# Transformer layer with stick-breaking attention, convolution, memory attention and feed-forward block

A Trainium2 kernel in Tile, and a series of changes to it. Each change is traced through the code, then its result is given.

The kernel splits the fp32 operands of its products into a high and a low `F32R` part and forms the projections with three matmuls per term in `mm3`. A `Stream` object interleaves the projection units with generators for attention, cross-attention and decode: each unit yields its PE cost, and timed events fire between the yields. `manual_schedule` keeps the tensor engine in the order in which the code emits its instructions, while Tile orders the other engines by data and slots. Small PSUM work shares the single `f` slot of `ps_1`; `vproj` keeps that slot for `ps[8]` across several row tiles and takes `"f"` out of `S_.done` meanwhile, so that callers which ask for `"f"` wait. Most projection outputs pass through six `sm` slots and decode data through three `kv` slots, with DRAM scratch between phases.

## The inputs

The reference program's inputs, by name, type and shape:

~~~text
x_prompt: float32 [1, 1024, 1024]
x_sample: float32 [8, 1, 1024]
mem_prompt: float32 [1, 256, 1024]
cache_k_pages: float32 [1, 160, 128, 8, 64]
cache_v_pages: float32 [1, 160, 128, 8, 64]
page_table: int32 [8, 16]
cache_mem_k: float32 [1, 8, 256, 4, 128]
cache_mem_v: float32 [1, 8, 256, 4, 128]
state_conv: float32 [1, 8, 2, 512]
g_mix_pre: float32 [1, 1024]
w_in: float32 [1, 1024, 3584]
b_sb: float32 [1, 8]
w_conv: float32 [1, 3, 512]
g_mem: float32 [1, 1024]
w_mem_kv: float32 [1, 1024, 1024]
w_gate: float32 [1, 1024, 3072]
b_gate: float32 [1, 3072]
w_sb_o: float32 [1, 512, 1024]
w_conv_o: float32 [1, 512, 1024]
w_xa_o: float32 [1, 512, 1024]
w_o: float32 [1, 1024, 1024]
g_mix_post: float32 [1, 1024]
g_ffn_pre: float32 [1, 1024]
w_up: float32 [1, 1024, 4096]
w_down: float32 [1, 4096, 1024]
g_ffn_post: float32 [1, 1024]
~~~

## The kernel

This version passes the check below. Parts that the changes do not touch are left out, as marked.

~~~python
import heapq
from contextlib import ExitStack
import concourse.bass as bass
import concourse.tile as tile
from concourse import mybir
from concourse.masks import make_identity
F32 = mybir.dt.float32
F32R = mybir.dt.float32r
BF16 = mybir.dt.bfloat16
I32 = mybir.dt.int32
AF = mybir.ActivationFunctionType
ALU = mybir.AluOpType
AX = mybir.AxisListType
PSUM = bass.MemoryType.PSUM
DRAM = bass.MemoryType.DRAM
P = 128
D = 1024
KT = D // P
S = 1024
NB = 8
NT = S + NB
CHUNKS = ((0, 384), (384, 384), (768, 264))
NC = len(CHUNKS)
TILES = [[(o, min(P, n - o)) for o in range(0, n, P)] for _, n in CHUNKS]
DFF = 4096
NMEM = 256
NPG = 16
EPS = 1e-6
XSC = 128.0 ** -0.5
NEG = -2.0 ** 100
G_POST, G_PRE, G_FFN, B_GATE, W_CONV, G_MIX, G_MEM = 0, 8, 16, 24, 48, 60, 68
def body(ctx, tc, I, O):
# ... lines 33 to 57 left out
    def pool(stack, name, bufs=1, **kw):
        return stack.enter_context(tc.tile_pool(name=name, bufs=bufs, reuse_waits="tile", **kw))
    nc.scalar.preload_act_table_set("natural_log_exp_and_others")
    dram = ctx.enter_context(tc.tile_pool(name="dram", bufs=1, space=DRAM))
    yscr = dram.tile([12, P, NT], F32, name="yscr")
    lgscr = dram.tile([24, P, NT], F32, name="lgscr")
    hscr = [dram.tile([P, KT, n], F32, name=f"hscr{c}") for c, (_, n) in enumerate(CHUNKS)]
    qscr = dram.tile([2, NB, 512], F32, name="qscr")
    dscr = dram.tile([2, NB, 512], F32, name="dscr")
    qhl = dram.tile([8, 2, 64, S], F32, name="qhl")
    khl = dram.tile([2, 8, 64, S], F32, name="khl")
    vscr = dram.tile([8, P, 8, P], F32, name="vscr")
    xqs = dram.tile([4, P, 2, S], F32, name="xqs")
    mkscr = dram.tile([4, P, 2, NMEM], F32, name="mkscr")
    mvscr = dram.tile([4, P, 2, 2, P], F32, name="mvscr")
    const = ctx.enter_context(tc.tile_pool(name="const", bufs=1))
    act = ctx.enter_context(tc.tile_pool(name="act", bufs=1))
    wp = ctx.enter_context(tc.tile_pool(name="wp", bufs=2))
    ident = const.tile([P, P], F32, name="ident")
    make_identity(nc, ident)
    identb = const.tile([P, P], BF16, name="identb")
    make_identity(nc, identb)
    maskb = const.tile([P, P], BF16, name="maskb")
# ... lines 81 to 83 left out
    ones_r = const.tile([P, P], F32R, name="ones_r")
    nc.vector.memset(ones_r.bitcast(F32), 1.0)
    eps = const.tile([P, 1], F32, name="eps")
    nc.vector.memset(eps, EPS)
    zero = const.tile([P, 1], F32, name="zero")
    nc.vector.memset(zero, 0.0)
    vecs = const.tile([P, 96], F32, name="vecs")
    bsb = const.tile([P, 8], F32, name="bsb")
    stT = const.tile([P, 4, 16], F32, name="stT")
    ptab = const.tile([1, NB * NPG], I32, name="ptab")
    def tok_rows(p, s, t0, rows):
        return p[t0:t0 + rows] if t0 < S else s[t0 - S:t0 - S + rows]
    def split(hi, lo, src, scale=None):
        if scale is None:
            nc.scalar.copy(out=hi, in_=src)
            nc.vector.tensor_tensor(out=lo, in0=src, in1=hi.bitcast(F32), op=ALU.subtract)
        else:
            nc.scalar.mul(out=hi, in_=src, mul=scale)
            nc.vector.scalar_tensor_tensor(out=lo, in0=src, scalar=scale, in1=hi.bitcast(F32),
                                           op0=ALU.mult, op1=ALU.subtract)
    def weights(src, pl=None, tag="w"):
        pl = pl or wp
        kt, n = src.shape[1], src.shape[2]
        assert kt * n == 1024
        raw = pl.tile([P, kt, n], F32, name=tag + "r")
        hi = pl.tile([P, kt, n], F32R, name=tag + "h")
        lo = pl.tile([P, kt, n], F32R, name=tag + "l")
        nc.sync.dma_start(out=raw, in_=src)
        split(hi, lo, raw)
        return hi, lo
    def wview(w, c0, n, k0=0, k1=None):
        return w.rearrange("(k p) n -> p k n", p=P)[:, k0:k1, c0:c0 + n]
    def mm3(ps, lh, ll, rh, rl, first, last):
        nc.tensor.matmul(out=ps, lhsT=lh, rhs=rh, start=first, stop=False)
        nc.tensor.matmul(out=ps, lhsT=lh, rhs=rl, start=False, stop=False)
        nc.tensor.matmul(out=ps, lhsT=ll, rhs=rh, start=False, stop=last)
    def act_tiles():
        return ([act.tile([P, KT, n], F32R, name=f"xh{c}") for c, (_, n) in enumerate(CHUNKS)],
                [act.tile([P, KT, n], F32R, name=f"xl{c}") for c, (_, n) in enumerate(CHUNKS)])
    def newton(r, v, t):
        nc.vector.tensor_tensor(out=t, in0=r, in1=r, op=ALU.mult)
        nc.vector.tensor_tensor(out=t, in0=t, in1=v, op=ALU.mult)
        nc.vector.tensor_scalar(out=t, in0=t, scalar1=-0.5, scalar2=1.5, op0=ALU.mult, op1=ALU.add)
        nc.vector.tensor_tensor(out=r, in0=r, in1=t, op=ALU.mult)
    class Stream:
        def __init__(self):
            self.t, self.seq, self.events, self.units, self.done = 0.0, 0, [], [], {"f"}
            self.cur = None
        def at(self, dt, fn):
            heapq.heappush(self.events, (self.t + dt, self.seq, fn))
            self.seq += 1
        def when(self, name, fn):
            if name in self.done:
                fn()
            else:
                self.at(1000, lambda: self.when(name, fn))
        def spawn(self, gen, dt=0.0):
            def step():
                try:
                    d = next(gen)
                except StopIteration:
                    return
                if isinstance(d, str):
                    self.when(d, step)
                else:
                    self.at(d, step)
            self.at(dt, step)
        def add(self, name, wfn, body):
            self.units.append((name, wfn, body))
        def _unit(self):
            if self.cur is None:
                if not self.units:
                    return None
                name, wfn, body = self.units.pop(0)
                wv = self.pre if self.pre is not None else wfn()
                self.pre = None
                self.cur = (name, body(wv, self._next))
            return self.cur
        pre = None
        def _next(self):
            if self.units and self.pre is None and self.units[0][1] is not None:
                self.pre = self.units[0][1]()
        def _fire(self):
            while self.events and self.events[0][0] <= self.t:
                heapq.heappop(self.events)[2]()
        def run(self, stop=None):
            while True:
                self._fire()
                if stop is not None and stop():
                    return
                u = self._unit()
# ... lines 175 to 184 left out
        def until(self, name):
            self.run(lambda: name in self.done)
    S_ = Stream()
    def cost(n):
        return 3 * n / 2.4
    def gemm(pp, xh, xl, evac, tag="g", order=range(NC)):
        def body(wv, nxt):
            nxt()
            for c in order:
                c0, cn = CHUNKS[c]
                ps = pp.tile([P, 512], F32, name=tag)[:, :cn]
                for k in range(KT):
                    mm3(ps, wv[0][:, k], wv[1][:, k], xh[c][:, k], xl[c][:, k], k == 0, k == KT - 1)
                    yield cost(cn)
                evac(c, slice(c0, c0 + cn), ps)
        return body
    LOW = 40000
    def low():
        return tc.high_priority(offset=-LOW)
    pe_order = ctx.enter_context(tc.manual_schedule(engines={nc.tensor.engine}))
    xh, xl = act_tiles()
    pab = ExitStack()
    pg = pool(pab, "ps_g", 2, space=PSUM)
    pf = ExitStack()
    sp_ = pool(pf, "fill", 6)
    patt = ExitStack()
    pz = pool(patt, "ps_z", 3, space=PSUM)
    p1 = pool(patt, "ps_1", 1, space=PSUM)
    dp = pool(patt, "dec", 1)
    kvp = pool(patt, "kv", 3)
    z = dp.tile([P, NPG, NB * 8], F32, name="z")
    w = dp.tile([P, NPG, NB * 8], F32, name="w")
    xs = dp.tile([P, 2, NB * 4], F32, name="xs")
    xw = dp.tile([P, 2, NB * 4], F32, name="xw")
    def small(shape, dt=F32, name="sm"):
        return sp_.tile(shape, dt, name=name, tag="sm")
# ... lines 221 to 223 left out
    def norm_rows(src, rows):
        xt = np_.tile([P, D], F32, name="xt", bufs=6)
        nc.sync.dma_start(out=xt[:rows], in_=src)
        junk = np_.tile([P, D], F32, name="junk", bufs=1)
        ss = np_.tile([P, 3], F32, name="ss", bufs=6)[:rows]
# ... lines 229 to 236 left out
    def norm_col(tiles, gcol, dh, dl, k):
        n = sum(r for _, r in tiles)
        zt = pz.tile([P, 512], F32, name="z")
# ... lines 240 to 249 left out
    vrow = np1.tile([96, P], F32, name="vrow")
# ... lines 251 to 259 left out
    vps = p1.tile([P, 4, P], F32, name="f")
    nc.tensor.transpose(out=vps[:, 0, :96], in_=vrow, identity=ident[:96, :96])
    nc.vector.tensor_copy(out=vecs, in_=vps[:, 0, :96])
    memh = np1.tile([P, KT, NMEM], F32R, name="memh")
    meml = np1.tile([P, KT, NMEM], F32R, name="meml")
    for k in range(KT):
        norm_col(mem_rows, G_MEM, memh, meml, k)
    def norm_x():
# ... lines 268 to 274 left out
        stt = np1.tile([16, 512], F32, name="stt")
# ... lines 276 to 278 left out
        pt = p1.tile([P, 4, P], F32, name="f")
# ... lines 280 to 282 left out
    def mem_k(h):
        def body(wv, nxt):
            nxt()
            ps = pg.tile([P, 512], F32, name="g")[:, :NMEM]
            for k in range(KT):
                mm3(ps, wv[0][:, k], wv[1][:, k], memh[:, k], meml[:, k], k == 0, k == KT - 1)
                yield cost(NMEM)
            kf = np_.tile([P, NMEM], F32, name="mkf")
            nc.scalar.copy(out=kf, in_=ps)
            mk = np_.tile([P, 2, NMEM], F32R, name="mk")
            split(mk[:, 0], mk[:, 1], kf)
            nc.sync.dma_start(out=mkscr[h], in_=mk.bitcast(F32))
            def late():
                pt = p1.tile([P, 4, P], F32, name="f")
                for t in range(2):
                    nc.tensor.transpose(out=pt[:, t], in_=kf[:, t * P:t * P + P], identity=ident)
                ko = np_.tile([P, 2, P], F32, name="mko")
                nc.vector.tensor_copy(out=ko, in_=pt[:, :2])
                nc.sync.dma_start(out=mk_prompt[:, h * P:(h + 1) * P].rearrange("(t p) d -> p t d", p=P), in_=ko)
            S_.at(1800, lambda: S_.when("f", late))
        return body
    mvps = {}
    def mem_v(hp, k0):
        def body(wv, nxt):
            nxt()
            if k0 == 0:
                mvps[hp] = [pg.tile([P, 512], F32, name="g")[:, :256] for t in range(2)]
            for k in range(4):
                for t in range(2):
                    ts = slice(t * P, t * P + P)
                    mm3(mvps[hp][t], memh[:, k0 + k, ts], meml[:, k0 + k, ts], wv[0][:, k], wv[1][:, k],
                        k0 + k == 0, k0 + k == KT - 1)
                    yield cost(256)
            if k0 == 0:
                return
            for t in range(2):
                vo = np_.tile([P, 256], F32, name="mvo")
                nc.scalar.copy(out=vo, in_=mvps[hp][t])
                nc.sync.dma_start(out=mv_prompt[t * P:t * P + P, hp * 256:hp * 256 + 256], in_=vo)
                mv = np_.tile([P, 2, 256], F32R, name="mv")
                split(mv[:, 0], mv[:, 1], vo)
                for i in range(2):
                    nc.sync.dma_start(out=mvscr[2 * hp:2 * hp + 2, :, i, t].rearrange("h p c -> p h c"),
                                      in_=mv[:, i].bitcast(F32).rearrange("p (h c) -> p h c", h=2))
        return body
    def rows_out(src, dst):
        pt = p1.tile([P, 4, P], F32, name="f")
        nc.tensor.transpose(out=pt[:NB, 0], in_=src, identity=ident)
        r = small([NB, P], name="ro")
        nc.vector.tensor_copy(out=r, in_=pt[:NB, 0])
        nc.sync.dma_start(out=dst, in_=r)
    def qproj(pr):
        def ev(c, cs, ps):
            ts = slice(cs.start, min(cs.stop, S))
            n = ts.stop - ts.start
            qh, ql = small([P, 384], F32R, "qh")[:, :n], small([P, 384], F32R, "ql")[:, :n]
            split(qh, ql, ps[:, :n], 0.125)
            for i, t in enumerate((qh, ql)):
                nc.sync.dma_start(out=qhl[2 * pr:2 * pr + 2, i, :, ts], in_=t.bitcast(F32))
            if cs.stop > S:
                qd = small([P, NB], name="qd")
                nc.scalar.mul(out=qd, in_=ps[:, n:], mul=0.125)
                S_.at(2500, lambda: S_.when("f", lambda: rows_out(qd, qscr[0, :, P * pr:P * pr + P])))
        return gemm(pg, xh, xl, ev, order=(2, 0, 1))
    def kproj(pr):
        def ev(c, cs, ps):
            ts = slice(cs.start, min(cs.stop, S))
            n = ts.stop - ts.start
            kf = small([P, 384], name="kf")[:, :cs.stop - cs.start]
            nc.scalar.copy(out=kf, in_=ps)
            kh, kl = small([P, 384], F32R, "kh")[:, :n], small([P, 384], F32R, "kl")[:, :n]
            split(kh, kl, kf[:, :n])
            for i, t in enumerate((kh, kl)):
                nc.sync.dma_start(out=khl[i, 2 * pr:2 * pr + 2, :, ts], in_=t.bitcast(F32))
            def late():
                pt = p1.tile([P, 4, P], F32, name="f")
                ko = small([P, 3, P], name="ko")
                for i, (o, rows) in enumerate(TILES[c]):
                    nc.tensor.transpose(out=pt[:rows, i], in_=kf[:, o:o + rows], identity=ident)
                m = n // P
                nc.vector.tensor_copy(out=ko[:, :m], in_=pt[:, :m])
                kc = slice(P * pr, P * pr + P)
                nc.sync.dma_start(out=k_prompt[ts, kc].rearrange("(t p) d -> p t d", p=P), in_=ko[:, :m])
                if m < len(TILES[c]):
                    nc.vector.tensor_copy(out=ko[:NB, m], in_=pt[:NB, m])
                    nc.sync.dma_start(out=k_sample[:, kc], in_=ko[:NB, m])
            S_.at(2500, lambda: S_.when("f", late))
        return gemm(pg, xh, xl, ev, order=(2, 0, 1))
    def vproj(half):
        cs = slice(half * 256, half * 256 + 256)
        def body(wv, nxt):
            wv, wb = wv
            nxt()
            ps = {}
            def acc(t, k0):
                c, o = t // 3, (t % 3) * P
                rows = P if t < 8 else NB
                wt = wb if k0 else wv
                for k in range(4):
                    mm3(ps[t][:rows], xh[c][:, k0 + k, o:o + rows], xl[c][:, k0 + k, o:o + rows],
                        wt[0][:, k], wt[1][:, k], k0 + k == 0, k0 + k == KT - 1)
                    yield cost(256)
            def ev(t):
                rows = P if t < 8 else NB
                vf = small([P, 256], name="vf")
                nc.scalar.copy(out=vf[:rows], in_=ps[t][:rows])
                nc.sync.dma_start(out=tok_rows(v_prompt, v_sample, t * P, rows)[:, cs], in_=vf[:rows])
                if t < 8:
                    vt = small([P, 384], F32R, name="vt").bitcast(F32)
                    vt = wk.tile([P, 2, 4, 64], F32R, name="vt", tag="th")
                    split(vt[:, :, 0:4:3], vt[:, :, 1:3], vf.rearrange("p (a e d) -> p a e d", e=2, d=64))
                    nc.sync.dma_start(out=vscr[4 * half:4 * half + 4, :, t].rearrange("h p c -> p h c"),
                                      in_=vt.bitcast(F32).rearrange("p a f d -> p (a f d)").rearrange("p (h c) -> p h c", h=4))
            for t in range(0, 8, 2):
                for i in (t, t + 1):
                    ps[i] = pg.tile([P, 512], F32, name="g")[:, :256]
                    yield from acc(i, 0)
                if t == 6:
                    ps[8] = p1.tile([P, 512], F32, name="f")[:, :256]
                    S_.done.discard("f")
                    yield from acc(8, 0)
                for i in (t, t + 1):
                    yield from acc(i, 4)
                    ev(i)
            yield from acc(8, 4)
            ev(8)
            S_.done.add("f")
        return body
    def gates(t):
        def ev(c, cs, ps):
            lg = small([P, 384], name="lg")[:, :cs.stop - cs.start]
            nc.scalar.activation(out=lg, in_=ps, func=AF.Identity, bias=vecs[:, B_GATE + t:B_GATE + t + 1])
            nc.sync.dma_start(out=lgscr[t][:, cs], in_=lg)
        return gemm(pg, xh, xl, ev)
    def xproj(h):
        def ev(c, cs, ps):
            ts = slice(cs.start, min(cs.stop, S))
            n = ts.stop - ts.start
            qh, ql = small([P, 384], F32R, "qh")[:, :n], small([P, 384], F32R, "ql")[:, :n]
            split(qh, ql, ps[:, :n])
            for i, t in enumerate((qh, ql)):
                nc.sync.dma_start(out=xqs[h, :, i, ts], in_=t.bitcast(F32))
            if cs.stop > S:
                qd = small([P, NB], name="qd")
                nc.scalar.copy(out=qd, in_=ps[:, n:])
                S_.at(2500, lambda: S_.when("f", lambda: rows_out(qd, qscr[1, :, P * h:P * h + P])))
        return gemm(pg, xh, xl, ev)
    def add_gemm(name, src, body):
        S_.add(name, lambda: weights(src), body)
    conv_t = {}
    def conv(f, part):
        def ev(c, cs, ps):
            if part == 0:
                if c == 0:
                    conv_t["cx"] = cp.tile([P, 2 + NT], F32, name="cx", bufs=1)
                    conv_t["cv"] = cp.tile([P, NT], F32, name="cv", bufs=1)
                    nc.gpsimd.memset(conv_t["cx"][:, 0:2], 0.0)
                nc.scalar.copy(out=conv_t["cx"][:, 2 + cs.start:2 + cs.stop], in_=ps)
                return
            cx, cv = conv_t["cx"], conv_t["cv"]
            if part == 1:
                o = cx[:, 2 + cs.start:2 + cs.stop]
                nc.vector.tensor_tensor(out=o, in0=ps, in1=o, op=ALU.mult)
                if c == NC - 1:
                    taps(cx, cv)
                return
            nc.vector.tensor_tensor(out=cv[:, cs], in0=ps, in1=cv[:, cs], op=ALU.mult)
            if c == NC - 1:
                nc.sync.dma_start(out=yscr[4 + f], in_=cv)
        def taps(cx, cv):
# ... lines 453 to 455 left out
            for i in (1, 2):
                nc.vector.scalar_tensor_tensor(out=o, in0=cx[:, i:i + S], scalar=wc[i], in1=o,
                                               op0=ALU.mult, op1=ALU.add)
            o = cv[:, S:NT]
            sv = stT[:, f].rearrange("p (b i) -> p b i", i=2)
            nc.vector.tensor_scalar(out=o, in0=sv[:, :, 0], scalar1=wc[0], scalar2=None, op0=ALU.mult)
            nc.vector.scalar_tensor_tensor(out=o, in0=sv[:, :, 1], scalar=wc[1], in1=o, op0=ALU.mult, op1=ALU.add)
            nc.vector.scalar_tensor_tensor(out=o, in0=cx[:, 2 + S:2 + NT], scalar=wc[2], in1=o,
                                           op0=ALU.mult, op1=ALU.add)
            def late():
                pt = p1.tile([P, 4, P], F32, name="f")
                nc.tensor.transpose(out=pt[:10, 0], in_=cx[:, S:2 + NT], identity=ident)
                cn = small([10, P], name="cn")
                nc.vector.tensor_copy(out=cn, in_=pt[:10, 0])
                fs = slice(f * P, (f + 1) * P)
                nc.sync.dma_start(out=conv_prompt[:, fs], in_=cn[0:2])
                nc.sync.dma_start(out=conv_sample[:, 1, fs], in_=cn[2:10])
            S_.at(3000, lambda: S_.when("f", late))
        return gemm(pg, xh, xl, ev)
    def zblock(h, q, hk, hl, qi):
        L = P * (qi + 1)
        cuts = (0, L) if L <= 512 else (0, L // 2, L)
        bias = bsb[:, h:h + 1]
        a = wk.tile([P, 1024], F32, name="a")[:, :L]
        m = wk.tile([P, 1024], F32, name="m", bufs=4)[:, :L]
        d = wk.tile([P, 1024], F32, name="d", bufs=1)[:, :L]
        zs = []
        for k0, k1 in zip(cuts[:-1], cuts[1:]):
            zt = pz.tile([P, 512], F32, name="z")
            kn = max(k1, k0 + 256)
            diag = k1 == L
            nc.tensor.matmul(out=zt[:, :kn - k0], lhsT=q, rhs=hk[:, k0:kn], start=True, stop=False)
            nc.tensor.matmul(out=zt[:, :kn - k0], lhsT=q, rhs=hl[:, k0:kn], start=False, stop=not diag)
            S_.t += 2 * (kn - k0) / 2.4
            if diag:
                nc.tensor.matmul(out=zt[:, k1 - k0 - P:k1 - k0], lhsT=identb, rhs=maskb, start=False, stop=True)
                S_.t += 60
            zz = zt[:, :k1 - k0]
            nc.scalar.activation(out=a[:, k0:k1], in_=zz, func=AF.Abs, bias=bias)
            nc.scalar.activation(out=m[:, k0:k1], in_=zz, func=AF.Relu, bias=bias)
            zs.append((zz, k0, k1))
        nc.scalar.activation(out=a, in_=a, func=AF.Exp, scale=-1.0)
        nc.vector.tensor_scalar(out=d, in0=a, scalar1=1.0, scalar2=1.0, op0=ALU.add, op1=ALU.subtract)
        nc.gpsimd.tensor_tensor(out=d, in0=a, in1=d, op=ALU.subtract)
        nc.scalar.activation(out=a, in_=a, func=AF.Ln, bias=1.0)
        nc.gpsimd.tensor_tensor(out=m, in0=m, in1=d, op=ALU.add)
        nc.vector.tensor_tensor_scan(out=m[:, ::-1], data0=m[:, ::-1], data1=a[:, ::-1],
                                     initial=0.0, op0=ALU.add, op1=ALU.add)
        for zz, k0, k1 in zs:
            nc.vector.scalar_tensor_tensor(out=m[:, k0:k1], in0=zz, scalar=bias, in1=m[:, k0:k1],
                                           op0=ALU.add, op1=ALU.subtract)
        nc.scalar.activation(out=m, in_=m, func=AF.Exp)
        return m
    ATT_NS = 74000.0
    LSUM = [(4 * qp + 3) * P for qp in range(4)]
    def attention():
        heads, hqs, ws = {}, {}, {}
        def load_k(h):
            hk = hd.tile([P, S], F32R, name="hk", bufs=1)
            hl = hd.tile([P, S], F32R, name="hl", bufs=1)
# ... lines 516 to 519 left out
        def load_v(h):
            hv = hd.tile([P, 8, P], F32R, name="hv")
            nc.sync.dma_start(out=hv.bitcast(F32), in_=vscr[h])
            heads[h][2] = hv
        def load_q(p):
            h, qp = divmod(p, 4)
            hq = hd.tile([P, 256], F32R, name="hq", bufs=3)
# ... lines 527 to 536 left out
        def tr(p, r, av):
            h, qp = divmod(p, 4)
            j0, last = 2 * r, r == qp
            pt = p1.tile([P, 2, 256], F32, name="wt")
# ... lines 541 to 547 left out
                        S_.t += 109
            th = wk.tile([P, 2, 256], F32R, name="th")
            tl = wk.tile([P, 2, 256], F32R, name="tl")
            split(th, tl, pt)
            av.append((th, tl))
        def pv(p, r, av):
            h, qp = divmod(p, 4)
            e = h % 2
            own = slice(64 * e, 64 * e + 64)
            oth = slice(64 - 64 * e, 128 - 64 * e)
            hv = heads[h][2]
            if r == 0:
                av[0] = p1.tile([P, 512], F32, name="av")[:, :256]
            th, tl = av[1 + r]
            for j in range(2):
                nc.tensor.matmul(out=av[0], lhsT=hv[:, 2 * r + j], rhs=th[:, j], start=(r + j == 0), stop=False)
                nc.tensor.matmul(out=av[0], lhsT=hv[:, 2 * r + j], rhs=tl[:, j], start=False, stop=(r == qp and j == 1))
                S_.t += 218
            if r == qp:
                tmp = wk.tile([P, 256], F32, name="yt2")
                nc.scalar.copy(out=tmp[own], in_=av[0][oth])
                nc.vector.tensor_tensor(out=tmp[own], in0=av[0][own], in1=tmp[own], op=ALU.add)
                nc.sync.dma_start(out=yscr[h // 2][own, qp * 256:(qp + 1) * 256], in_=tmp[own])
# ... lines 571 to 581 left out
        for p in range(32):
# ... lines 583 to 588 left out
            R = qp + 1
            nxt = LSUM[(qp + 1) % 4] / sum(LSUM)
            W = ATT_NS * (0.6 * nxt + 0.4 * R / 10)
            evs = []
            if p < 31:
                evs += [(0.0, qk, (p + 1, 0)), (0.42 * W, qk, (p + 1, 1))]
            else:
                W *= 0.5
            av = [None]
            for r in range(R):
                t0 = (r + 0.1) / R * W
                evs += [(t0, tr, (p, r, av)), (t0 + max(1800.0, min(3500.0, 0.6 * W / R)), pv, (p, r, av))]
            evs.sort(key=lambda e: e[0])
            t0 = S_.t
            for t, fn, args in evs:
                yield max(0.0, t0 + t - S_.t)
                fn(*args)
            yield max(0.0, t0 + W - S_.t)
        S_.done.add("att")
    def xattn():
        for h in range(4):
            yield f"x{h}p"
            yield 5000
            mk = cp.tile([P, 2, NMEM], F32R, name="mk", bufs=1)
            mv = cp.tile([P, 2, 2, P], F32R, name="mv", bufs=1)
            nc.sync.dma_start(out=mk.bitcast(F32), in_=mkscr[h])
            nc.sync.dma_start(out=mv.bitcast(F32), in_=mvscr[h])
            for q0 in range(0, S, 256):
                xq = cp.tile([P, 2, 256], F32R, name="xq")
                nc.sync.dma_start(out=xq.bitcast(F32), in_=xqs[h][:, :, q0:q0 + 256])
                yield XA_NS
                yield "f"
                sc = p1.tile([P, 2, 256], F32, name="f")
                for j in range(2):
                    qs = slice(j * P, (j + 1) * P)
                    mm3(sc[:, j], xq[:, 0, qs], xq[:, 1, qs], mk[:, 0], mk[:, 1], True, True)
                    S_.t += cost(256)
                mx = cp.tile([P, 2], F32, name="mx")
                nc.vector.tensor_reduce(out=mx, in_=sc, axis=AX.X, op=ALU.max)
                nc.vector.tensor_scalar(out=mx, in0=mx, scalar1=-XSC, scalar2=None, op0=ALU.mult)
                sm = cp.tile([P, 2], F32, name="sm")
                pr = cp.tile([P, 2, 256], F32, name="pr", bufs=1)
                for j in range(2):
                    nc.scalar.activation(out=pr[:, j], in_=sc[:, j], func=AF.Exp, scale=XSC, bias=mx[:, j:j + 1],
                                         accum_out=sm[:, j:j + 1])
                nc.vector.reciprocal(out=sm, in_=sm)
                nc.vector.tensor_tensor(out=pr, in0=pr, in1=sm.unsqueeze(2).to_broadcast([P, 2, 256]), op=ALU.mult)
                yield XA_NS
                yield "f"
                pt = p1.tile([P, 2, 256], F32, name="f")
                for t in range(2):
                    for j in range(2):
                        nc.tensor.transpose(out=pt[:, t, j * P:(j + 1) * P], in_=pr[:, j, t * P:(t + 1) * P],
                                            identity=ident)
                        S_.t += 109
                th = wk.tile([P, 2, 256], F32R, name="xth", tag="th")
                tl = wk.tile([P, 2, 256], F32R, name="xtl", tag="tl")
                split(th, tl, pt)
                yield XA_NS
                yield "f"
                av = p1.tile([P, 512], F32, name="f")[:, :256]
                for t in range(2):
                    mm3(av, mv[:, 0, t], mv[:, 1, t], th[:, t], tl[:, t], t == 0, t == 1)
                    S_.t += cost(256)
                yo = cp.tile([P, 256], F32, name="yo", bufs=1)
                nc.scalar.copy(out=yo, in_=av)
                nc.sync.dma_start(out=yscr[8 + h][:, q0:q0 + 256], in_=yo)
        S_.done.add("xa")
    XA_NS = 7500.0
    z4 = z.rearrange("p g (b h) -> p g b h", h=8)
    w4 = w.rearrange("p g (b h) -> p g b h", h=8)
    xs4 = xs.rearrange("p t (b h) -> p t b h", h=4)
    xw4 = xw.rearrange("p t (b h) -> p t b h", h=4)
    gathers = []
    KN_NS, VN_NS = 3700.0, 3000.0
    def kv_tile(name="kv"):
        return kvp.tile([P, 1024], F32, name=name, tag="kv")
    def pages(cache, b, u):
        t = kv_tile().rearrange("p (g c) -> p g c", g=2)
        with ExitStack() as order:
            if gathers:
                order.enter_context(tc.issue_after(gathers[-1].ins))
            for j in range(2):
                i = b * NPG + u * 2 + j
                v = nc.values_load(ptab[0:1, i:i + 1], engines=[nc.sync.engine], min_val=0, max_val=n_phys - 1)
                last = nc.sync.dma_start(out=t[:, j], in_=cache[bass.ds(v, 1)].rearrange("o p d -> (o p) d"))
        gathers.append(last)
        return t
    def dec_sum(i, b, acc):
        hi = kvp.tile([P, 1024], F32R, name="hl", tag="kv")
        split(hi[:, :512], hi[:, 512:], acc)
        yield 9000
        yield "f"
        ps = p1.tile([P, 512], F32, name="f")[:1]
        nc.tensor.matmul(out=ps, lhsT=ones_r[:, 0:1], rhs=hi[:, :512], start=True, stop=False)
        nc.tensor.matmul(out=ps, lhsT=ones_r[:, 0:1], rhs=hi[:, 512:], start=False, stop=True)
        S_.t += 430
        row = dp.tile([P, 512], F32, name="row", tag="qb")[:1]
        nc.scalar.copy(out=row, in_=ps)
        nc.sync.dma_start(out=dscr[i, b:b + 1], in_=row)
    def dec_out(i, kt0):
        yd = kv_tile("yd")[:NB, :512]
        nc.sync.dma_start(out=yd, in_=dscr[i])
        yield 8000
        yield "f"
        pt = p1.tile([P, 4, P], F32, name="f")
        for f in range(4):
            nc.tensor.transpose(out=pt[:, f, :NB], in_=yd[:, f * P:(f + 1) * P], identity=ident[:NB, :NB])
            S_.t += 60
        yt = dp.tile([P, 4, NB], F32, name="yt")
        nc.vector.tensor_copy(out=yt, in_=pt[:, :, :NB])
        nc.sync.dma_start(out=yscr[kt0:kt0 + 4, :, S:NT].rearrange("k p t -> p k t"), in_=yt)
    def decode():
        yield "q3"
        yield 8000
        for b in range(NB):
            with low():
                qb = dp.tile([P, 512], F32, name="qb")
# ... lines 707 to 716 left out
        for b in range(NB):
            with low():
                t = kv_tile().rearrange("p (t c) -> p t c", t=2)
                nc.sync.dma_start(out=t, in_=cmk[b])
                qb = dp.tile([P, 512], F32, name="qb")
# ... lines 722 to 731 left out
        for i in (1, 0):
            zh, m = zz[:, i * 512:(i + 1) * 512], wf[:, i * 512:(i + 1) * 512]
            a = dp.tile([P, 512], F32, name="da", bufs=2)
            d = dp.tile([P, 512], F32, name="dd")
# ... lines 736 to 745 left out
        for g0 in (12, 8, 4, 0):
            yield "f"
            pt = p1.tile([P, 4, P], F32, name="f")
# ... lines 749 to 751 left out
            st = dp.tile([P, 512], F32, name="st", tag="da", bufs=2)[:64]
# ... lines 753 to 758 left out
            pt = p1.tile([P, 8, 64], F32, name="f")
# ... lines 760 to 767 left out
        pt = p1.tile([P, 4, P], F32, name="f")
# ... lines 769 to 771 left out
        mx = dp.tile([32, 2], F32, name="dmx")
        sm = mx[:, 1:2]
        mx = mx[:, 0:1]
        nc.vector.tensor_reduce(out=mx, in_=sv, axis=AX.X, op=ALU.max)
        nc.vector.tensor_scalar(out=mx, in0=mx, scalar1=-XSC, scalar2=None, op0=ALU.mult)
        pr = dp.tile([P, 512], F32, name="va")[:32, :NMEM]
        nc.scalar.activation(out=pr, in_=sv, func=AF.Exp, scale=XSC, bias=mx, accum_out=sm)
        nc.vector.reciprocal(out=sm, in_=sm)
        nc.vector.tensor_scalar(out=pr, in0=pr, scalar1=sm, scalar2=None, op0=ALU.mult)
        yield 8000
        yield "f"
        pt = p1.tile([P, 4, P], F32, name="f")
        for t in range(2):
            nc.tensor.transpose(out=pt[:, t, :32], in_=pr[:, t * P:(t + 1) * P], identity=ident[:32, :32])
        nc.vector.tensor_copy(out=xw, in_=pt[:, :2, :32])
        for b in range(NB):
            with low():
# ... lines 789 to 791 left out
                wv = xw4[:, :, b, :].unsqueeze(3).to_broadcast([P, 2, 4, P])
                nc.vector.tensor_tensor(out=tv, in0=tv, in1=wv, op=ALU.mult)
                nc.gpsimd.tensor_tensor(out=t[:, 0], in0=t[:, 0], in1=t[:, 1], op=ALU.add)
            S_.spawn(dec_sum(1, b, t[:, 0]), 3000)
            yield VN_NS
        for b in range(NB):
            acc = dp.tile([P, 512], F32, name="va")
            for u in range(8):
                with low():
                    t = pages(v_pages, b, u)
                    wv = w4[:, 2 * u:2 * u + 2, b, :].unsqueeze(3).to_broadcast([P, 2, 8, 64])
                    tv = t.rearrange("p g (h d) -> p g h d", d=64)
                    nc.vector.tensor_tensor(out=tv, in0=tv, in1=wv, op=ALU.mult)
                    if u == 0:
                        nc.gpsimd.tensor_tensor(out=acc, in0=t[:, 0], in1=t[:, 1], op=ALU.add)
                    else:
                        nc.gpsimd.tensor_tensor(out=t[:, 0], in0=t[:, 0], in1=t[:, 1], op=ALU.add)
# ... lines 809 to 827 left out
    def add_q(i):
        add_gemm(f"q{i}", wview(w_in, P * i, P), qproj(i))
    def add_k(i):
        add_gemm(f"k{i}", wview(w_in, 512 + P * i, P), kproj(i))
    def add_v(i):
        S_.add(f"v{i}", lambda: [weights(wview(w_in, 1024 + 256 * i, 256, k0, k0 + 4)) for k0 in (0, 4)], vproj(i))
# ... lines 834 to 852 left out
    def chunk_rstd(pl, pp, acc):
        n = acc.shape[1]
        sh = pl.tile([P, 384], F32R, name="sh", bufs=1)[:, :n]
        sl = pl.tile([P, 384], F32R, name="sl", bufs=1)[:, :n]
        split(sh, sl, acc)
        yield 2500
        ps = pp.tile([P, 512], F32, name="st", bufs=1)[:, :n]
# ... lines 860 to 862 left out
        r = pl.tile([P, 384], F32, name="rs")[:, :n]
        v = pl.tile([P, 384], F32, name="sq")[:, :n]
        t = pl.tile([P, 384], F32, name="sq")[:, :n]
# ... lines 866 to 870 left out
    def add_square(pl, acc, src, first, eng):
        if first:
            nc.scalar.activation(out=acc, in_=src, func=AF.Square)
        else:
            sq = pl.tile([P, 384], F32, name="sq")[:, :acc.shape[1]]
# ... lines 876 to 878 left out
    with ExitStack() as pc:
# ... lines 880 to 883 left out
        macc = mp.tile([P, KT, NT], F32, name="macc")
        lgs = {}
        def load_lg(bi, n):
            br = (1, 2, 0)[bi]
            lg = ck.tile([P, NT], F32, name="lg", bufs=3)
# ... lines 889 to 892 left out
        def load_ys(bi):
            br = (1, 2, 0)[bi]
            yss[bi] = []
            for k in range(4):
                yr = ck.tile([P, NT], F32, name="yr")
                nc.sync.dma_start(out=yr, in_=yscr[4 * br + k])
                yh = yp.tile([P, NT], F32R, name="yh")
                yl = yp.tile([P, NT], F32R, name="yl")
                split(yh, yl, yr)
                yss[bi].append((yh, yl))
        def merge(bi, n2):
            def body(wv, nxt):
                if bi == 0 and n2 == 0:
                    load_ys(0)
                    load_lg(0, 0)
                nxt()
                wh, wl = wv
                ys = yss[bi]
                for n in (n2, n2 + 1):
                    if n + 1 < KT:
                        load_lg(bi, n + 1)
                    elif bi < 2:
                        load_lg(bi + 1, 0)
                        load_ys(bi + 1)
                    lg = lgs[bi, n]
                    ns = slice((n % 2) * P, (n % 2) * P + P)
                    pss = [pm.tile([P, 512], F32, name="m")[:, :cn] for _, cn in CHUNKS]
                    idx = [(c, k) for k in range(4) for c in range(NC)] if n == 0 else \
                        [(c, k) for c in range(NC) for k in range(4)]
                    for c, k in idx:
                        c0, cn = CHUNKS[c]
                        cs = slice(c0, c0 + cn)
                        ps = pss[c]
                        mm3(ps, wh[:, k, ns], wl[:, k, ns], ys[k][0][:, cs], ys[k][1][:, cs], k == 0, k == 3)
                        yield cost(cn)
                        if k < 3:
                            continue
                        if bi == 0:
                            nc.vector.tensor_tensor(out=macc[:, n, cs], in0=ps, in1=lg[:, cs], op=ALU.mult)
                            continue
                        nc.vector.tensor_tensor(out=lg[:, cs], in0=ps, in1=lg[:, cs], op=ALU.mult)
                        eng = nc.gpsimd if bi == 1 else nc.vector
                        eng.tensor_tensor(out=macc[:, n, cs], in0=macc[:, n, cs], in1=lg[:, cs], op=ALU.add)
                        if bi == 2:
                            split(mh[c][:, n], ml[c][:, n], macc[:, n, cs])
# ... lines 938 to 949 left out
    wop = tc.tile_pool(name="pd_wo", bufs=KT, reuse_waits="tile", side="right")
    wop = pwo.enter_context(wop)
    wo = {}
    def load_wo(n):
        raw = wp.tile([P, KT, P], F32, name="wr")
        hi = wop.tile([P, KT, P], F32R, name="woh")
        lo = wop.tile([P, KT, P], F32R, name="wol")
# ... lines 957 to 959 left out
    def oproj(c, n):
        c0, cn = CHUNKS[c]
        def body(wv, nxt):
            if n == 0:
                mos[c] = (ck.tile([P, KT, 384], F32, name="mo")[:, :, :cn],
                          ck.tile([P, 384], F32, name="acc")[:, :cn])
            if c == 0 and n == 0:
                load_wo(0)
                load_wo(1)
            if c == 0 and n + 2 < KT:
                load_wo(n + 2)
            mo, acc = mos[c]
            wh, wl = wo[n]
            ps = pu.tile([P, 512], F32, name="u")[:, :cn]
            for k in range(KT):
                mm3(ps, wh[:, k], wl[:, k], mh[c][:, k], ml[c][:, k], k == 0, k == KT - 1)
                yield cost(cn)
            nc.scalar.copy(out=mo[:, n], in_=ps)
            add_square(ck, acc, ps, n == 0, nc.gpsimd)
            if n == KT - 1:
                S_.spawn(post(c))
        return body
    mos = {}
    def post(c):
# ... lines 984 to 986 left out
        for o, rows in TILES[c]:
            xt = ck.tile([P, D], F32, name="xt", bufs=3)
# ... lines 989 to 992 left out
        acc = ck.tile([P, 384], F32, name="acc")[:, :cn]
        yield 1500
        for n in range(KT):
            pt = pt_.tile([P, 512], F32, name="t")[:, :cn]
# ... lines 997 to 1018 left out
    fr = tc.tile_pool(name="pe_r", bufs=1, reuse_waits="tile", side="right")
    fr = pd.enter_context(fr)
    facc = fr.tile([P, KT, NT], F32, name="facc")
    NF = DFF // P
    ffs = {}
    def up(f, order=range(NC)):
        def ev(c, cs, ps):
            r = rk.tile([P, 384], F32, name="r", bufs=2)[:, :cs.stop - cs.start]
            nc.scalar.activation(out=r, in_=ps, func=AF.Relu)
            nc.vector.scalar_tensor_tensor(out=r, in0=ps, scalar=0.0, in1=r, op0=ALU.max, op1=ALU.mult)
            split(ffs[f][0][:, cs], ffs[f][1][:, cs], r)
        def body(wv, nxt):
            if f not in ffs:
                ffs[f] = (fr.tile([P, NT], F32R, name="fh", bufs=4), fr.tile([P, NT], F32R, name="fl", bufs=4))
                upw[f] = wv
            yield from gemm(pu, hh, hl, ev, tag="u", order=order)(upw[f], nxt)
# ... lines 1035 to 1037 left out
    def add_up(f):
        add_gemm(f"up{f}", wview(w_up, f * P, P), up(f))
# ... lines 1040 to 1050 left out
    wdp = pool(pd, "pe_wd", 3)
    def wdown(f, pl=None):
        src = w_down[f * P:(f + 1) * P].unsqueeze(1)
        if pl is None:
            return weights(src, wdp, "d")
        return weights(src, wp, "w")
    def down(f0, wds, n, c):
# ... lines 1058 to 1060 left out
        ps = pw.tile([P, 512], F32, name="w")[:, :cn]
# ... lines 1062 to 1073 left out
    def downs(f):
        def body(wv, nxt):
            nxt()
            for n in range(KT):
                for c in range(NC):
                    yield from down(f, wv, n, c)
        return body
    def finish(c):
        c0, cn = CHUNKS[c]
        cs = slice(c0, c0 + cn)
        ht = act.tile([P, KT, cn], F32, name="ht", tag=f"xh{c}")
        ys = act.tile([P, KT, cn], F32, name="ys", tag=f"xl{c}").rearrange("p k n -> p (k n)")
        nc.sync.dma_start(out=ht, in_=hscr[c])
        sa = fk.tile([P, 384], F32, name="sa")[:, :cn]
# ... lines 1088 to 1092 left out
        for i, (o, rows) in enumerate(TILES[c]):
            yo = ys[:, i * D:(i + 1) * D] if (i + 1) * D <= KT * cn else wdp.tile([P, D], F32, name="dr")
            for n0 in range(0, KT, 4):
                pt = pw.tile([P, 4, P], F32, name="w")
# ... lines 1097 to 1106 left out
    LAST = NF - 4
# ... lines 1108 to 1114 left out
    def last(c):
        def body(wv, nxt):
            if c == 0:
                lw["w"] = [wdown(LAST), wdown(LAST + 1), wdown(LAST + 2, wp), wdown(LAST + 3, wp)]
            ws = [tuple(t.rearrange("p a b -> p (a b)").unsqueeze(1) for t in w2) for w2 in lw["w"]]
            for n in range(KT):
                yield from down(LAST, ws, n, c)
            S_.spawn(finish(c))
# ... lines 1123 to 1127 left out
_INS = ['x_prompt', 'x_sample', 'mem_prompt', 'cache_k_pages', 'cache_v_pages', 'page_table', 'cache_mem_k',
        'cache_mem_v', 'state_conv', 'g_mix_pre', 'w_in', 'b_sb', 'w_conv', 'g_mem', 'w_mem_kv', 'w_gate', 'b_gate',
        'w_sb_o', 'w_conv_o', 'w_xa_o', 'w_o', 'g_mix_post', 'g_ffn_pre', 'w_up', 'w_down', 'g_ffn_post']
_OUTS = [(1, 1024, 1024), (8, 1, 1024), (1, 1, 1024, 8, 64), (1, 1, 1024, 8, 64), (1, 1, 2, 512),
         (1, 1, 256, 4, 128), (1, 1, 256, 4, 128), (1, 8, 1, 8, 64), (1, 8, 1, 8, 64), (1, 8, 2, 512)]
def kernel(**inputs):
# ... lines 1134 to 1138 left out
    for name in _INS:
        a = np.ascontiguousarray(inputs[name])
        arrays[f"in_{name}"] = a
        I[name] = nc.dram_tensor(f"in_{name}", a.shape, mybir.dt.from_np(a.dtype), kind="ExternalInput").ap()
    for i, shape in enumerate(_OUTS):
        O.append(nc.dram_tensor(f"out_{i}", shape, F32, kind="ExternalOutput").ap())
# ... lines 1145 to 1150 left out
~~~

## The check

Each version is built for the chip and then run in the instruction-level simulator with its race detector on. The run must end, and the outputs must be finite and agree with the reference within bounds. A version can fail by a data race (a PSUM bank conflict among them), a semaphore race, a deadlock, NaN or inf, wrong values, a read of memory that it has not written, or a refusal by the build. The simulator fills memory that was never written with NaN and refuses most reads of bytes that still belong to an earlier tile. Tile gives a tile its slot at its first write; tiles of one tag take their slots in the order in which the code first writes them, while other ready work may be reordered; a deadlock over slots is found when the kernel is built.

## Change 1, to the kernel above

~~~diff
--- before.py
+++ after.py
@@ -133,10 +133,12 @@
             heapq.heappush(self.events, (self.t + dt, self.seq, fn))
             self.seq += 1
         def when(self, name, fn):
-            if name in self.done:
+            if name in self.done and (name != "f" or self.t >= self.f_next):
+                if name == "f":
+                    self.f_next = self.t + 4000
                 fn()
             else:
-                self.at(1000, lambda: self.when(name, fn))
+                self.at(500, lambda: self.when(name, fn))
         def spawn(self, gen, dt=0.0):
             def step():
                 try:
@@ -159,7 +161,7 @@
                 self.pre = None
                 self.cur = (name, body(wv, self._next))
             return self.cur
-        pre = None
+        pre, f_next = None, 0.0
         def _next(self):
             if self.units and self.pre is None and self.units[0][1] is not None:
                 self.pre = self.units[0][1]()
@@ -196,11 +198,19 @@
                 for k in range(KT):
                     mm3(ps, wv[0][:, k], wv[1][:, k], xh[c][:, k], xl[c][:, k], k == 0, k == KT - 1)
                     yield cost(cn)
-                evac(c, slice(c0, c0 + cn), ps)
+                with high():
+                    evac(c, slice(c0, c0 + cn), ps)
         return body
-    LOW = 40000
+    LOW, HIGH = 40000, 4000
     def low():
         return tc.high_priority(offset=-LOW)
+    def high():
+        return tc.high_priority(offset=HIGH)
+    def highp(fn):
+        def g():
+            with high():
+                fn()
+        return g
     pe_order = ctx.enter_context(tc.manual_schedule(engines={nc.tensor.engine}))
     xh, xl = act_tiles()
     pab = ExitStack()
@@ -354,6 +364,7 @@
             split(kh, kl, kf[:, :n])
             for i, t in enumerate((kh, kl)):
                 nc.sync.dma_start(out=khl[i, 2 * pr:2 * pr + 2, :, ts], in_=t.bitcast(F32))
+            @highp
             def late():
                 pt = p1.tile([P, 4, P], F32, name="f")
                 ko = small([P, 3, P], name="ko")
@@ -462,6 +473,7 @@
             nc.vector.scalar_tensor_tensor(out=o, in0=sv[:, :, 1], scalar=wc[1], in1=o, op0=ALU.mult, op1=ALU.add)
             nc.vector.scalar_tensor_tensor(out=o, in0=cx[:, 2 + S:2 + NT], scalar=wc[2], in1=o,
                                            op0=ALU.mult, op1=ALU.add)
+            @highp
             def late():
                 pt = p1.tile([P, 4, P], F32, name="f")
                 nc.tensor.transpose(out=pt[:10, 0], in_=cx[:, S:2 + NT], identity=ident)
@@ -548,7 +560,8 @@
                         S_.t += 109
             th = wk.tile([P, 2, 256], F32R, name="th")
             tl = wk.tile([P, 2, 256], F32R, name="tl")
-            split(th, tl, pt)
+            with high():
+                split(th, tl, pt)
             av.append((th, tl))
         def pv(p, r, av):
             h, qp = divmod(p, 4)
@@ -597,7 +610,7 @@
             av = [None]
             for r in range(R):
                 t0 = (r + 0.1) / R * W
-                evs += [(t0, tr, (p, r, av)), (t0 + max(1800.0, min(3500.0, 0.6 * W / R)), pv, (p, r, av))]
+                evs += [(t0, tr, (p, r, av)), (t0 + max(2200.0, min(5500.0, 0.75 * W / R)), pv, (p, r, av))]
             evs.sort(key=lambda e: e[0])
             t0 = S_.t
             for t, fn, args in evs:
@@ -614,7 +627,7 @@
             nc.sync.dma_start(out=mk.bitcast(F32), in_=mkscr[h])
             nc.sync.dma_start(out=mv.bitcast(F32), in_=mvscr[h])
             for q0 in range(0, S, 256):
-                xq = cp.tile([P, 2, 256], F32R, name="xq")
+                xq = cp.tile([P, 2, 256], F32R, name="xq", bufs=1)
                 nc.sync.dma_start(out=xq.bitcast(F32), in_=xqs[h][:, :, q0:q0 + 256])
                 yield XA_NS
                 yield "f"
@@ -624,13 +637,14 @@
                     mm3(sc[:, j], xq[:, 0, qs], xq[:, 1, qs], mk[:, 0], mk[:, 1], True, True)
                     S_.t += cost(256)
                 mx = cp.tile([P, 2], F32, name="mx")
-                nc.vector.tensor_reduce(out=mx, in_=sc, axis=AX.X, op=ALU.max)
-                nc.vector.tensor_scalar(out=mx, in0=mx, scalar1=-XSC, scalar2=None, op0=ALU.mult)
                 sm = cp.tile([P, 2], F32, name="sm")
                 pr = cp.tile([P, 2, 256], F32, name="pr", bufs=1)
-                for j in range(2):
-                    nc.scalar.activation(out=pr[:, j], in_=sc[:, j], func=AF.Exp, scale=XSC, bias=mx[:, j:j + 1],
-                                         accum_out=sm[:, j:j + 1])
+                with high():
+                    nc.vector.tensor_reduce(out=mx, in_=sc, axis=AX.X, op=ALU.max)
+                    nc.vector.tensor_scalar(out=mx, in0=mx, scalar1=-XSC, scalar2=None, op0=ALU.mult)
+                    for j in range(2):
+                        nc.scalar.activation(out=pr[:, j], in_=sc[:, j], func=AF.Exp, scale=XSC, bias=mx[:, j:j + 1],
+                                             accum_out=sm[:, j:j + 1])
                 nc.vector.reciprocal(out=sm, in_=sm)
                 nc.vector.tensor_tensor(out=pr, in0=pr, in1=sm.unsqueeze(2).to_broadcast([P, 2, 256]), op=ALU.mult)
                 yield XA_NS
@@ -643,7 +657,8 @@
                         S_.t += 109
                 th = wk.tile([P, 2, 256], F32R, name="xth", tag="th")
                 tl = wk.tile([P, 2, 256], F32R, name="xtl", tag="tl")
-                split(th, tl, pt)
+                with high():
+                    split(th, tl, pt)
                 yield XA_NS
                 yield "f"
                 av = p1.tile([P, 512], F32, name="f")[:, :256]
@@ -651,7 +666,8 @@
                     mm3(av, mv[:, 0, t], mv[:, 1, t], th[:, t], tl[:, t], t == 0, t == 1)
                     S_.t += cost(256)
                 yo = cp.tile([P, 256], F32, name="yo", bufs=1)
-                nc.scalar.copy(out=yo, in_=av)
+                with high():
+                    nc.scalar.copy(out=yo, in_=av)
                 nc.sync.dma_start(out=yscr[8 + h][:, q0:q0 + 256], in_=yo)
         S_.done.add("xa")
     XA_NS = 7500.0
@@ -660,7 +676,7 @@
     xs4 = xs.rearrange("p t (b h) -> p t b h", h=4)
     xw4 = xw.rearrange("p t (b h) -> p t b h", h=4)
     gathers = []
-    KN_NS, VN_NS = 3700.0, 3000.0
+    KN_NS, VN_NS, DS_NS = 3700.0, 3200.0, 20000.0
     def kv_tile(name="kv"):
         return kvp.tile([P, 1024], F32, name=name, tag="kv")
     def pages(cache, b, u):
@@ -675,9 +691,11 @@
         gathers.append(last)
         return t
     def dec_sum(i, b, acc):
+        yield DS_NS
         hi = kvp.tile([P, 1024], F32R, name="hl", tag="kv")
-        split(hi[:, :512], hi[:, 512:], acc)
-        yield 9000
+        with high():
+            split(hi[:, :512], hi[:, 512:], acc)
+        yield 4000
         yield "f"
         ps = p1.tile([P, 512], F32, name="f")[:1]
         nc.tensor.matmul(out=ps, lhsT=ones_r[:, 0:1], rhs=hi[:, :512], start=True, stop=False)
~~~

The change spaces grants of `"f"` by 4000, raises the priority of several evacuations, cuts `xq` to one buffer and delays the split in `dec_sum` by `DS_NS`. Two things are to be checked: whether the three `kv` slots suffice while `dec_sum` holds `t[:, 0]` before writing `hi`, and whether the single `va` slot frees `acc` before the next `b` needs it.

In the second memory loop each `t` is multiplied and folded into `t[:, 0]`, and its last reader is the split in `dec_sum(1, b, t[:, 0])`. That generator is spawned 3000 units later and now begins with `yield DS_NS`, so the split is emitted 23000 units after its `t`. The loop meanwhile advances every `VN_NS` = 3200 units, so the `t` of `b` = 3 is due after 9600. In `kv` order the loop's first four tiles are therefore four `t` tiles, with no `hi` among them.

`kvp` has three slots. `t` of `b` = 0, 1 and 2 fill them, and the load of the fourth waits. Freeing the first needs the split that reads it; that split writes `hi`, also of tag `kv`, which stands behind the fourth `t` and would itself need a slot. No slot is ever released, and the PE stops at the matmuls on `hi`.

`acc` sits in the single `va` slot. Its first write reads a `t` from `pages`, a `kv` tile still further back, so that place is never reached.

Verdict: it deadlocks.

Result: the version deadlocked.

~~~text
DeadlockException: Deadlock detected!
Tile hv_10671 (needed by I-10672, InstDMACopy from kernel.py::534) is waiting for a slot of tag 'hv' (without tag= or offset=, a tile's tag is its name) of pool 'pb_hd' (bufs=2); all of that tag's slots are held by hv_8114, hv_9142.
Tile kv_8818 (needed by I-8819, InstDMACopy from kernel.py::808) is waiting for a slot of tag 'kv' (without tag= or offset=, a tile's tag is its name) of pool 'kv' (bufs=3); all of that tag's slots are held by kv_8704, kv_8749, kv_8789.
Tile hk_10054 (needed by I-10056, InstDMACopy from kernel.py::530) is waiting for a slot of tag 'hk' (without tag= or offset=, a tile's tag is its name) of pool 'pb_hd' (bufs=1); all of that tag's slots are held by hk_8692.
[cut]
~~~

## Change 2, to the kernel above

This one passes the check and is taken as given; a later change starts from it.

~~~diff
--- before.py
+++ after.py
@@ -133,10 +133,12 @@
             heapq.heappush(self.events, (self.t + dt, self.seq, fn))
             self.seq += 1
         def when(self, name, fn):
-            if name in self.done:
+            if name in self.done and (name != "f" or self.t >= self.f_next):
+                if name == "f":
+                    self.f_next = self.t + 4000
                 fn()
             else:
-                self.at(1000, lambda: self.when(name, fn))
+                self.at(500, lambda: self.when(name, fn))
         def spawn(self, gen, dt=0.0):
             def step():
                 try:
@@ -159,7 +161,7 @@
                 self.pre = None
                 self.cur = (name, body(wv, self._next))
             return self.cur
-        pre = None
+        pre, f_next = None, 0.0
         def _next(self):
             if self.units and self.pre is None and self.units[0][1] is not None:
                 self.pre = self.units[0][1]()
~~~

## Change 3, on top of change 2

~~~diff
--- before.py
+++ after.py
@@ -198,11 +198,19 @@
                 for k in range(KT):
                     mm3(ps, wv[0][:, k], wv[1][:, k], xh[c][:, k], xl[c][:, k], k == 0, k == KT - 1)
                     yield cost(cn)
-                evac(c, slice(c0, c0 + cn), ps)
+                with high():
+                    evac(c, slice(c0, c0 + cn), ps)
         return body
-    LOW = 40000
+    LOW, HIGH = 40000, 4000
     def low():
         return tc.high_priority(offset=-LOW)
+    def high():
+        return tc.high_priority(offset=HIGH)
+    def highp(fn):
+        def g():
+            with high():
+                fn()
+        return g
     pe_order = ctx.enter_context(tc.manual_schedule(engines={nc.tensor.engine}))
     xh, xl = act_tiles()
     pab = ExitStack()
@@ -294,6 +302,7 @@
             mk = np_.tile([P, 2, NMEM], F32R, name="mk")
             split(mk[:, 0], mk[:, 1], kf)
             nc.sync.dma_start(out=mkscr[h], in_=mk.bitcast(F32))
+            @highp
             def late():
                 pt = p1.tile([P, 4, P], F32, name="f")
                 for t in range(2):
@@ -328,6 +337,9 @@
                                       in_=mv[:, i].bitcast(F32).rearrange("p (h c) -> p h c", h=2))
         return body
     def rows_out(src, dst):
+        with high():
+            rows_out_(src, dst)
+    def rows_out_(src, dst):
         pt = p1.tile([P, 4, P], F32, name="f")
         nc.tensor.transpose(out=pt[:NB, 0], in_=src, identity=ident)
         r = small([NB, P], name="ro")
@@ -616,7 +628,7 @@
             nc.sync.dma_start(out=mk.bitcast(F32), in_=mkscr[h])
             nc.sync.dma_start(out=mv.bitcast(F32), in_=mvscr[h])
             for q0 in range(0, S, 256):
-                xq = cp.tile([P, 2, 256], F32R, name="xq")
+                xq = cp.tile([P, 2, 256], F32R, name="xq", bufs=1)
                 nc.sync.dma_start(out=xq.bitcast(F32), in_=xqs[h][:, :, q0:q0 + 256])
                 yield XA_NS
                 yield "f"
@@ -626,13 +638,14 @@
                     mm3(sc[:, j], xq[:, 0, qs], xq[:, 1, qs], mk[:, 0], mk[:, 1], True, True)
                     S_.t += cost(256)
                 mx = cp.tile([P, 2], F32, name="mx")
-                nc.vector.tensor_reduce(out=mx, in_=sc, axis=AX.X, op=ALU.max)
-                nc.vector.tensor_scalar(out=mx, in0=mx, scalar1=-XSC, scalar2=None, op0=ALU.mult)
                 sm = cp.tile([P, 2], F32, name="sm")
                 pr = cp.tile([P, 2, 256], F32, name="pr", bufs=1)
-                for j in range(2):
-                    nc.scalar.activation(out=pr[:, j], in_=sc[:, j], func=AF.Exp, scale=XSC, bias=mx[:, j:j + 1],
-                                         accum_out=sm[:, j:j + 1])
+                with high():
+                    nc.vector.tensor_reduce(out=mx, in_=sc, axis=AX.X, op=ALU.max)
+                    nc.vector.tensor_scalar(out=mx, in0=mx, scalar1=-XSC, scalar2=None, op0=ALU.mult)
+                    for j in range(2):
+                        nc.scalar.activation(out=pr[:, j], in_=sc[:, j], func=AF.Exp, scale=XSC, bias=mx[:, j:j + 1],
+                                             accum_out=sm[:, j:j + 1])
                 nc.vector.reciprocal(out=sm, in_=sm)
                 nc.vector.tensor_tensor(out=pr, in0=pr, in1=sm.unsqueeze(2).to_broadcast([P, 2, 256]), op=ALU.mult)
                 yield XA_NS
@@ -645,7 +658,8 @@
                         S_.t += 109
                 th = wk.tile([P, 2, 256], F32R, name="xth", tag="th")
                 tl = wk.tile([P, 2, 256], F32R, name="xtl", tag="tl")
-                split(th, tl, pt)
+                with high():
+                    split(th, tl, pt)
                 yield XA_NS
                 yield "f"
                 av = p1.tile([P, 512], F32, name="f")[:, :256]
@@ -653,7 +667,8 @@
                     mm3(av, mv[:, 0, t], mv[:, 1, t], th[:, t], tl[:, t], t == 0, t == 1)
                     S_.t += cost(256)
                 yo = cp.tile([P, 256], F32, name="yo", bufs=1)
-                nc.scalar.copy(out=yo, in_=av)
+                with high():
+                    nc.scalar.copy(out=yo, in_=av)
                 nc.sync.dma_start(out=yscr[8 + h][:, q0:q0 + 256], in_=yo)
         S_.done.add("xa")
     XA_NS = 7500.0
~~~

The change raises the scheduling priority of `gemm` evacuations, `rows_out`, `late` in `mem_k` and several PSUM reads in `xattn`, and gives `xq` one buffer. Two things are to be checked: whether the single `xq` slot is free of its `sc` matmuls before the next load lands, and whether raised instructions still obtain `sm` slots without blocking the readers that release them.

`xq` is written by one `nc.sync.dma_start` and read only by the six matmuls of the two `mm3(sc[:, j], ...)` calls. The next trip's load is emitted after this trip's `pt`, `av` and `yo`. Those six matmuls need `mk`, their own `xq` and the `f` slot, none of which comes from the next load. With one slot the next load waits for them. The only readers of that load are the next `sc` matmuls, already behind these six in PE order, so the added wait closes no circle.

`high()` and `highp` change priority only. No `yield`, `S_.at` or `S_.t` line is touched, so the PE order equals that of the version it starts from. Tiles of tag `sm` are first written in code order, so a raised `evac` or `rows_out` cannot take a slot ahead of an earlier tile. Work that is ready stays ready until it runs, so choosing another ready instruction first removes no release. The six `sm` slots pass through the same sequence of tiles, and data dependences still order every PSUM reader after its matmuls.

Verdict: it passes the check.

Result: the version passed the check.

## Change 4, on top of change 3

~~~diff
--- before.py
+++ after.py
@@ -368,6 +368,7 @@
             split(kh, kl, kf[:, :n])
             for i, t in enumerate((kh, kl)):
                 nc.sync.dma_start(out=khl[i, 2 * pr:2 * pr + 2, :, ts], in_=t.bitcast(F32))
+            @highp
             def late():
                 pt = p1.tile([P, 4, P], F32, name="f")
                 ko = small([P, 3, P], name="ko")
@@ -476,6 +477,7 @@
             nc.vector.scalar_tensor_tensor(out=o, in0=sv[:, :, 1], scalar=wc[1], in1=o, op0=ALU.mult, op1=ALU.add)
             nc.vector.scalar_tensor_tensor(out=o, in0=cx[:, 2 + S:2 + NT], scalar=wc[2], in1=o,
                                            op0=ALU.mult, op1=ALU.add)
+            @highp
             def late():
                 pt = p1.tile([P, 4, P], F32, name="f")
                 nc.tensor.transpose(out=pt[:10, 0], in_=cx[:, S:2 + NT], identity=ident)
@@ -562,7 +564,8 @@
                         S_.t += 109
             th = wk.tile([P, 2, 256], F32R, name="th")
             tl = wk.tile([P, 2, 256], F32R, name="tl")
-            split(th, tl, pt)
+            with high():
+                split(th, tl, pt)
             av.append((th, tl))
         def pv(p, r, av):
             h, qp = divmod(p, 4)
@@ -611,7 +614,7 @@
             av = [None]
             for r in range(R):
                 t0 = (r + 0.1) / R * W
-                evs += [(t0, tr, (p, r, av)), (t0 + max(1800.0, min(3500.0, 0.6 * W / R)), pv, (p, r, av))]
+                evs += [(t0, tr, (p, r, av)), (t0 + max(2200.0, min(5500.0, 0.75 * W / R)), pv, (p, r, av))]
             evs.sort(key=lambda e: e[0])
             t0 = S_.t
             for t, fn, args in evs:
@@ -677,7 +680,7 @@
     xs4 = xs.rearrange("p t (b h) -> p t b h", h=4)
     xw4 = xw.rearrange("p t (b h) -> p t b h", h=4)
     gathers = []
-    KN_NS, VN_NS = 3700.0, 3000.0
+    KN_NS, VN_NS, DS_NS = 3700.0, 3200.0, 20000.0
     def kv_tile(name="kv"):
         return kvp.tile([P, 1024], F32, name=name, tag="kv")
     def pages(cache, b, u):
@@ -692,9 +695,11 @@
         gathers.append(last)
         return t
     def dec_sum(i, b, acc):
+        yield DS_NS
         hi = kvp.tile([P, 1024], F32R, name="hl", tag="kv")
-        split(hi[:, :512], hi[:, 512:], acc)
-        yield 9000
+        with high():
+            split(hi[:, :512], hi[:, 512:], acc)
+        yield 4000
         yield "f"
         ps = p1.tile([P, 512], F32, name="f")[:1]
         nc.tensor.matmul(out=ps, lhsT=ones_r[:, 0:1], rhs=hi[:, :512], start=True, stop=False)
@@ -791,7 +796,7 @@
         mx = mx[:, 0:1]
         nc.vector.tensor_reduce(out=mx, in_=sv, axis=AX.X, op=ALU.max)
         nc.vector.tensor_scalar(out=mx, in0=mx, scalar1=-XSC, scalar2=None, op0=ALU.mult)
-        pr = dp.tile([P, 512], F32, name="va")[:32, :NMEM]
+        pr = dp.tile([P, 512], F32, name="va", bufs=2)[:32, :NMEM]
         nc.scalar.activation(out=pr, in_=sv, func=AF.Exp, scale=XSC, bias=mx, accum_out=sm)
         nc.vector.reciprocal(out=sm, in_=sm)
         nc.vector.tensor_scalar(out=pr, in0=pr, scalar1=sm, scalar2=None, op0=ALU.mult)
@@ -812,7 +817,7 @@
             S_.spawn(dec_sum(1, b, t[:, 0]), 3000)
             yield VN_NS
         for b in range(NB):
-            acc = dp.tile([P, 512], F32, name="va")
+            acc = dp.tile([P, 512], F32, name="va", bufs=2)
             for u in range(8):
                 with low():
                     t = pages(v_pages, b, u)
~~~

The change raises the priority of more evacuations, moves `pv` later, delays the split in `dec_sum` by `DS_NS` and gives `va` two buffers. Two things are to be checked: whether two `va` slots cover each `acc` until its delayed split, and whether three `kv` slots suffice while delayed `dec_sum` calls hold `t[:, 0]` and have yet to write `hi`.

`va` now has two slots, used by `pr` and then by the `acc` tiles of the page loop. The first write of each `acc` is the `nc.gpsimd.tensor_tensor` at `u == 0`, which reads a `t` from `pages`, a tile of tag `kv`. That loop follows the second memory loop in the code, so its tiles come later in `kv` order, and what happens in the memory loop decides first.

There `dec_sum(1, b, t[:, 0])` is spawned 3000 units after its `t` and then yields `DS_NS` = 20000 before it writes `hi`. The loop steps every 3200 units, so the `t` of `b` = 3 is due at 9600, long before the first `hi` at 23000.

The tiles of `b` = 0, 1 and 2 fill the three `kv` slots, and the load of the fourth `t` waits. The slot of `b` = 0 is freed only after its split, raised or not. That split writes `hi`, which needs a `kv` slot and is queued behind the waiting `t`. All three slots stay held, and the PE stops behind the matmuls on `hi`.

Verdict: it deadlocks.

Result: the version deadlocked.

~~~text
DeadlockException: Deadlock detected!
Tile kv_8818 (needed by I-8819, InstDMACopy from kernel.py::812) is waiting for a slot of tag 'kv' (without tag= or offset=, a tile's tag is its name) of pool 'kv' (bufs=3); all of that tag's slots are held by kv_8704, kv_8749, kv_8789.
Tile hv_10671 (needed by I-10672, InstDMACopy from kernel.py::538) is waiting for a slot of tag 'hv' (without tag= or offset=, a tile's tag is its name) of pool 'pb_hd' (bufs=2); all of that tag's slots are held by hv_8114, hv_9142.
Tile hk_10054 (needed by I-10056, InstDMACopy from kernel.py::534) is waiting for a slot of tag 'hk' (without tag= or offset=, a tile's tag is its name) of pool 'pb_hd' (bufs=1); all of that tag's slots are held by hk_8692.
[cut]
~~~

## Change 5, to the kernel above

~~~diff
--- before.py
+++ after.py
@@ -393,20 +393,21 @@
                     split(vt[:, :, 0:4:3], vt[:, :, 1:3], vf.rearrange("p (a e d) -> p a e d", e=2, d=64))
                     nc.sync.dma_start(out=vscr[4 * half:4 * half + 4, :, t].rearrange("h p c -> p h c"),
                                       in_=vt.bitcast(F32).rearrange("p a f d -> p (a f d)").rearrange("p (h c) -> p h c", h=4))
-            for t in range(0, 8, 2):
-                for i in (t, t + 1):
-                    ps[i] = pg.tile([P, 512], F32, name="g")[:, :256]
-                    yield from acc(i, 0)
-                if t == 6:
+            for g in (0, 4):
+                for t in range(g, g + 4, 2):
+                    b = pg.tile([P, 512], F32, name="g")
+                    ps[t], ps[t + 1] = b[:, :256], b[:, 256:]
+                    yield from acc(t, 0)
+                    yield from acc(t + 1, 0)
+                if g == 4:
                     ps[8] = p1.tile([P, 512], F32, name="f")[:, :256]
-                    S_.done.discard("f")
                     yield from acc(8, 0)
-                for i in (t, t + 1):
-                    yield from acc(i, 4)
-                    ev(i)
+                    nxt()
+                for t in range(g, g + 4):
+                    yield from acc(t, 4)
+                    ev(t)
             yield from acc(8, 4)
             ev(8)
-            S_.done.add("f")
         return body
     def gates(t):
         def ev(c, cs, ps):
@@ -425,7 +426,7 @@
             if cs.stop > S:
                 qd = small([P, NB], name="qd")
                 nc.scalar.copy(out=qd, in_=ps[:, n:])
-                S_.at(2500, lambda: S_.when("f", lambda: rows_out(qd, qscr[1, :, P * h:P * h + P])))
+                S_.at(2500, lambda: rows_out(qd, qscr[1, :, P * h:P * h + P]))
         return gemm(pg, xh, xl, ev)
     def add_gemm(name, src, body):
         S_.add(name, lambda: weights(src), body)
@@ -470,7 +471,7 @@
                 fs = slice(f * P, (f + 1) * P)
                 nc.sync.dma_start(out=conv_prompt[:, fs], in_=cn[0:2])
                 nc.sync.dma_start(out=conv_sample[:, 1, fs], in_=cn[2:10])
-            S_.at(3000, lambda: S_.when("f", late))
+            S_.at(3000, late)
         return gemm(pg, xh, xl, ev)
     def zblock(h, q, hk, hl, qi):
         L = P * (qi + 1)
@@ -617,7 +618,6 @@
                 xq = cp.tile([P, 2, 256], F32R, name="xq")
                 nc.sync.dma_start(out=xq.bitcast(F32), in_=xqs[h][:, :, q0:q0 + 256])
                 yield XA_NS
-                yield "f"
                 sc = p1.tile([P, 2, 256], F32, name="f")
                 for j in range(2):
                     qs = slice(j * P, (j + 1) * P)
~~~

The change pairs `vproj` accumulators in halves of one `g` tile, processes four row tiles per group and removes the `"f"` hold and three waits on it. Two things are to be checked: whether `ps[t]` keeps its partial sum when `ps[t + 1]` starts in the same bank, and whether no other `f` tile falls between the matmuls of `ps[8]` in PE order.

`b` holds 512 fp32 columns, one 2 KiB bank. `acc(t, 0)` sums k = 0 to 3 into the left half; `acc(t + 1, 0)` then opens the right half with start true. The Trainium skill's PSUM page says that such a matmul clears the written-bits of the whole bank on its quadrants. `acc(t, 4)` runs with start false, finds clear bits and overwrites, so four of the eight k terms are lost for t = 0, 2, 4 and 6. That fault is met only by a kernel that builds.

`ps[8]` now keeps the single `f` slot over `acc(8, 0)`, four `acc(t, 4)` and `acc(8, 4)`: 24 yields of 320, or 7680 units. No printed line now takes `"f"` out of `S_.done`, so each remaining `yield "f"` passes at once, and `xattn` steps on every 7500 units plus its own PE time.

Nothing keeps its `sc`, `pt` or `av` out of the hold in PE order. The PE work of such a tile waits for `f`; `ps[8]` frees it at `ev(8)`; `ev(8)` needs matmuls queued behind that work. The build finds this circle first.

Verdict: it deadlocks.

Result: the version deadlocked.

~~~text
DeadlockException: Deadlock detected!
Tile cx_5239 (needed by I-5241, InstMemset from kernel.py::440) is waiting for a slot of tag 'cx' (without tag= or offset=, a tile's tag is its name) of pool 'pb_br' (bufs=1); all of that tag's slots are held by cx_4455.
Tile mk_4671 (needed by I-4673, InstDMACopy from kernel.py::615) is waiting for a slot of tag 'mk' (without tag= or offset=, a tile's tag is its name) of pool 'pb_br' (bufs=1); all of that tag's slots are held by mk_2408.
Tile mv_4672 (needed by I-4674, InstDMACopy from kernel.py::616) is waiting for a slot of tag 'mv' (without tag= or offset=, a tile's tag is its name) of pool 'pb_br' (bufs=1); all of that tag's slots are held by mv_2409.
[cut]
~~~
